# A change to a kernel

A Trainium2 kernel in Tile for eight cores. Each change is traced through the code before it is run; then its result is given, and at the end why.

## The inputs

From the reference program:

~~~python
D_MODEL = 1024
BATCH = 1
SEQ = 512
DEPTH = 2
SSM_HEAD_DIM = 64
SSM_HEADS = D_MODEL // SSM_HEAD_DIM
SSM_WIDTH = SSM_HEADS * SSM_HEAD_DIM
SSM_GROUPS = 2
SSM_STATE = 128
SSM_CONV = 7
SSM_CHUNK = 128
ATTN_HEAD_DIM = 64
ATTN_HEADS = D_MODEL // ATTN_HEAD_DIM
ATTN_KV_HEADS = ATTN_HEADS // 4
ATTN_WIDTH = ATTN_HEADS * ATTN_HEAD_DIM
KV_WIDTH = ATTN_KV_HEADS * ATTN_HEAD_DIM
WINDOW = 128
ATTN_BLOCK = 128
KEY_SPAN = ATTN_BLOCK + 2 * WINDOW
REL_BUCKETS = 32
REL_MAX_DIST = 128
MIX_WIDTH = SSM_WIDTH + ATTN_WIDTH
D_FF = 256 * ((8 * D_MODEL // 3 + 255) // 256)
FFN_CONV = 3
NORM_EPS = 1e-6
BC_WIDTH = SSM_GROUPS * SSM_STATE
CONV_CH = SSM_WIDTH + 2 * BC_WIDTH
Z_END = SSM_WIDTH
XBC_END = Z_END + CONV_CH
DT_END = XBC_END + 2 * SSM_HEADS
Q_END = DT_END + ATTN_WIDTH
K_END = Q_END + KV_WIDTH
IN_COLS = K_END + KV_WIDTH
kernel_name = "hymba_ssd_swa_convffn_encoder"
_drawn_inputs = setup_float32
def setup_float32(seed: int = 0) -> dict:
    key = jax.random.key(0)
    ks = jax.random.split(key, 20)
    f32 = jnp.float32
    def nrm(k, shape, scale):
        return jax.random.normal(k, shape, f32) * scale
    dt0 = jnp.exp(jax.random.uniform(ks[6], (DEPTH, 2, SSM_HEADS), f32,
                                     math.log(1e-3), math.log(1e-1)))
    return {
        "x": nrm(ks[0], (BATCH, SEQ, D_MODEL), 1.0),
        "rel_bias": nrm(ks[1], (REL_BUCKETS, ATTN_HEADS), 0.5),
        "norm1_w": 1.0 + nrm(ks[2], (DEPTH, D_MODEL), 0.05),
        "w_in": nrm(ks[3], (DEPTH, D_MODEL, IN_COLS), D_MODEL ** -0.5),
        "conv_w": nrm(ks[4], (DEPTH, SSM_CONV, CONV_CH), SSM_CONV ** -0.5),
        "conv_b": nrm(ks[5], (DEPTH, CONV_CH), 0.01),
        "dt_bias": dt0 + jnp.log(-jnp.expm1(-dt0)),
        "a_log": jnp.log(jax.random.uniform(ks[7], (DEPTH, 2, SSM_HEADS), f32, 1.0, 16.0)),
        "d_skip": 1.0 + nrm(ks[8], (DEPTH, SSM_HEADS), 0.1),
        "ssm_norm_w": 1.0 + nrm(ks[9], (DEPTH, SSM_WIDTH), 0.05),
        "attn_sink": nrm(ks[10], (DEPTH, ATTN_HEADS), 0.5),
        "w_out": nrm(ks[11], (DEPTH, MIX_WIDTH, D_MODEL), MIX_WIDTH ** -0.5),
        "norm2_w": 1.0 + nrm(ks[12], (DEPTH, D_MODEL), 0.05),
        "w_up": nrm(ks[13], (DEPTH, D_MODEL, 2 * D_FF), D_MODEL ** -0.5),
        "ffn_conv_w": nrm(ks[14], (DEPTH, FFN_CONV, D_FF), FFN_CONV ** -0.5),
        "ffn_conv_b": nrm(ks[15], (DEPTH, D_FF), 0.01),
        "w_down": nrm(ks[16], (DEPTH, D_FF, D_MODEL), D_FF ** -0.5),
        "final_norm_w": 1.0 + nrm(ks[17], (D_MODEL,), 0.05),
    }
def setup_float32(seed=0):
    import zlib
    import numpy as np
    out = dict(_drawn_inputs(seed))
    spreads = {}
    factors = {'conv_b': 3.829, 'attn_sink': 8.0, 'ffn_conv_b': 8.0}
    for name, (base, spread) in spreads.items():
        noise = np.random.default_rng([zlib.crc32(name.encode()), seed]).standard_normal(out[name].shape)
        drawn = base * np.exp(spread * noise) if base else spread * noise
        out[name] = __import__('jax').numpy.asarray(drawn.astype(out[name].dtype))
    for name, factor in factors.items():
        out[name] = (out[name] * factor).astype(out[name].dtype)
    return out
def setup_inputs():
    return {k: jnp.asarray(v).astype(jnp.bfloat16) for k, v in setup_float32(0).items()}
~~~

## The kernel

This version passes the check below. Parts that the changes do not touch are left out, as marked.

~~~python
from contextlib import ExitStack
import ml_dtypes
import numpy as np
import concourse.bass as bass
from concourse import mybir
A = mybir.ActivationFunctionType
O = mybir.AluOpType
X = mybir.AxisListType.X
BF = mybir.dt.bfloat16
F32 = mybir.dt.float32
EPS = 1e-6
GROUPS = [list(range(8))]
FT = ((0, 128), (128, 128), (256, 96))
NEG = -1.0e30
SYNC_DEP = mybir.DependencyInfo(mybir.DependencyClass.Sync, mybir.DependencyReason.DATA)
def input_shard_spec():
    e = ("core_a", "core_b", "hbm")
    return {
        "x": (None, None, e),
        "rel_bias": (None, e),
        "norm1_w": (None, e),
        "dt_bias": (None, None, e),
        "a_log": (None, None, e),
# ... lines 24 to 30 stand in the diff
        "final_norm_w": (e,),
    }
def _bucket(rel):
    n = abs(rel)
    if n < 8:
        b = n
    else:
        b = 8 + sum(n >= t for t in (12, 16, 23, 32, 46, 64, 91))
    return b + (16 if rel > 0 else 0)
def _constants():
    i = np.arange(128)
    ident = (i[:, None] == i[None, :]).astype(np.float32)
    anti = ident[::-1].copy()
# ... lines 44 to 48 left out
    cst = np.concatenate([ident, anti, tri, ones, tre, ones, maskf, maskb], axis=1)
# ... lines 50 to 58 left out
def _kernel(tc, ins, outs):
# ... lines 60 to 62 left out
    cst_d = nc.inline_tensor(cst_np, name="cst_tab")
# ... lines 64 to 66 left out
    pid = nc.sync.partition_id()
    grp = pid // 4
    kvh = pid // 2
    pid_a = nc.scalar.partition_id()
    grp_a = pid_a // 4
    pid_v = nc.vector.partition_id()
    with ExitStack() as es:
        cp = es.enter_context(tc.sbuf_pool(name="const", bufs=1))
        wp = es.enter_context(tc.sbuf_pool(name="wts", bufs=1))
        rp = es.enter_context(tc.sbuf_pool(name="recv", bufs=1))
        sp = es.enter_context(tc.sbuf_pool(name="work", bufs=1))
        s1 = es.enter_context(tc.sbuf_pool(name="work1", bufs=1))
        s2 = es.enter_context(tc.sbuf_pool(name="work2", bufs=2))
        s3 = es.enter_context(tc.sbuf_pool(name="work3", bufs=3))
        s4 = es.enter_context(tc.sbuf_pool(name="work4", bufs=4))
        pp = {t: es.enter_context(tc.psum_pool(name="ps_" + t, bufs=n)) for t, n in (("acc", 3), ("cum", 2), ("s", 3))}
        def psum(tag, shape=(128, 512), dt=F32):
            return pp[tag].tile(list(shape), dt, name=tag, tag=tag)
        def after(inst, earlier):
            tc.add_manual_dep(inst.ins, earlier.ins.name, SYNC_DEP, reason="start this load later")
        cst = cp.tile([128, 1536], BF, name="cst")
        oh = s3.tile([32, 512], BF, name="oh", tag="xp")
        band = s2.tile([2, 512], F32, name="band", tag="dg")
        ident = cst[:, 0:128]
        anti = cst[:, 128:256]
        tof = cst[:, 256:768]
        tob = cst[:, 768:1280]
        ones1 = cst[:, 384:385]
        onesf = cst[:, 384:512]
        maskf = cst[:, 1280:1408]
        maskb = cst[:, 1408:1536]
# ... lines 98 to 120 stand in the diff
        def load_wup(l):
            src = ins["w_up"][l, :, :].rearrange("(k p) c -> p k c", p=128)
            return [nc.sync.dma_start(out=W[l][3][:, :, 352 * u:352 * u + 352], in_=src[:, :, bass.ds(pid * 352 + 2816 * u, 352)]) for u in range(2)]
        def load_wdown(l):
            src = ins["w_down"][l, :, :].rearrange("(r f) c -> f r c", r=8)
# ... lines 126 to 140 stand in the diff
            ("cwx", ins["conv_w"][:, :, bass.ds(pid_a * 128, 128)], 14, 128),
            ("cwB", ins["conv_w"][:, :, bass.ds(grp_a * 128 + 1024, 128)], 14, 128),
            ("cwC", ins["conv_w"][:, :, bass.ds(grp_a * 128 + 1280, 128)], 14, 128),
            ("cbx", ins["conv_b"][:, bass.ds(pid_a * 128, 128)], 2, 128),
            ("cbB", ins["conv_b"][:, bass.ds(grp_a * 128 + 1024, 128)], 2, 128),
            ("cbC", ins["conv_b"][:, bass.ds(grp_a * 128 + 1280, 128)], 2, 128),
            ("sn", ins["ssm_norm_w"][:, :].rearrange("l (k p) -> l k p", p=128), 16, 128),
            ("fw0", ins["ffn_conv_w"][:, :, 0:128], 6, 128),
            ("fw1", ins["ffn_conv_w"][:, :, 128:256], 6, 128),
            ("fw2", ins["ffn_conv_w"][:, :, 256:352], 6, 96),
# ... lines 151 to 156 stand in the diff
            row += n
        smb = cp.tile([128, 24], BF, name="smb")
        for o, n, ap in (
            (0, 8, ins["dt_bias"][:, :, :].rearrange("a b c -> (a b c)")), (8, 8, ins["a_log"][:, :, :].rearrange("a b c -> (a b c)")),
            (16, 4, ins["attn_sink"][:, :].rearrange("a b -> (a b)")), (20, 4, ins["d_skip"][:, :].rearrange("a b -> (a b)")),
        ):
            nc.scalar.dma_start(out=smb[:, o:o + n], in_=ap.partition_broadcast(128))
        relb = cp.tile([32, 2], BF, name="relb")
# ... lines 165 to 229 stand in the diff
            for ti, nm in enumerate("BCx"):
                for j in range(7):
                    d = diag["c", l, nm, j] = dtile[l][:, 7 * ti + j, :]
                    nc.vector.tensor_scalar(d, ident, C("cw" + nm, l, j), None, O.mult)
            d = diag["d", l] = dtile[l][:, 21, :]
            nc.vector.tensor_scalar(d, ident, dcol[:, l:l + 1], None, O.mult)
        def build_ffn(l):
            for ti in range(3):
                for j in range(3):
                    d = diag["f", l, ti, j] = dtile[l][:, 22 + 3 * ti + j, :]
                    nc.vector.tensor_scalar(d, ident, C(f"fw{ti}", l, j), None, O.mult)
        def scale_wout(l):
            for k in range(8):
                nc.vector.tensor_scalar(W[l][2][:, k, :], W[l][2][:, k, :], C("sn", l, k), None, O.mult)
        def C(key, l, i=0, n=128):
# ... lines 245 to 259 stand in the diff
            sm = [128, 4, 4]
            d0 = s2.tile(sm, F32, name="d0")
            nc.vector.tensor_tensor(d0[:], pvv[:, :, 64:68], rcb.broadcast_to(sm), O.mult)
            nc.vector.tensor_tensor(d0[:], d0[:], smb[:, 4 * l:4 * l + 4].unsqueeze(1).broadcast_to(sm), O.add)
            ad = s2.tile(sm, F32, name="ad")
            nc.vector.scalar_tensor_tensor(ad[:], d0[:], -1.0, d0[:], O.mult, O.min)
            nc.scalar.activation(ad[:], ad[:], A.Exp)
            nc.scalar.activation(ad[:], ad[:], A.Ln, bias=1.0)
            dt = s2.tile(sm, F32, name="dt")
            nc.vector.scalar_tensor_tensor(dt[:], d0[:], 0.0, ad[:], O.max, O.add)
            lnd = s2.tile(sm, F32, name="lnd")
            nc.vector.tensor_scalar(lnd[:], dt[:], 1e-18, None, O.max)
            nc.scalar.activation(lnd[:], lnd[:], A.Ln)
            af = s2.tile(sm, F32, name="af")
            nc.vector.tensor_tensor(af[:], dt[:], aneg[:, 4 * l:4 * l + 4].unsqueeze(1).broadcast_to(sm), O.mult)
            ahl = s2.tile([128, 2, 4, 4], BF, name="ahl")
            nc.vector.tensor_copy(ahl[:, 0], af[:])
            nc.vector.tensor_tensor(ahl[:, 1], af[:], ahl[:, 0], O.subtract)
            pc = psum("cum", sm)
            for d, tri in ((0, tof[:, 0:128]), (1, tob[:, 0:128])):
                for q in range(2):
                    nc.tensor.matmul(pc[:, :, 2 * d:2 * d + 2], tri, ahl[:, q, :, 2 * d:2 * d + 2], start=q == 0, stop=False)
                for c in range(3):
                    for q in range(2):
                        nc.tensor.matmul(pc[:, c + 1:4, 2 * d:2 * d + 2], onesf,
                                         ahl[:, q, c:c + 1, 2 * d:2 * d + 2].broadcast_to([128, 3 - c, 2]),
                                         start=False, stop=c == 2 and q == 1)
            bia = s2.tile(sm, F32, name="bia")
# ... lines 288 to 297 stand in the diff
            def decay(h, d):
                hd = 2 * d + h
                to, mk = (tof, maskf) if d == 0 else (tob, maskb)
                sc = 1.0 if d == 0 else -1.0
                pcb = psum("cum")
                for c in range(4):
                    for q in range(2):
                        nc.tensor.matmul(pcb[:, 128 * c:512], ahl[:, q, c, hd:hd + 1].broadcast_to([128, 128]), to[:, 0:512 - 128 * c],
                                         start=c == 0 and q == 0, stop=c == 3 and q == 1)
                for i in range(4):
                    lo, hi = (128 * (i + 1), 512) if d == 0 else (0, 128 * i)
                    if lo < hi:
                        nc.scalar.activation(dec[:, h, i, lo:hi], pcb[:, lo:hi], A.Exp, scale=sc, bias=bia[:, i, hd:hd + 1])
                nc.tensor.matmul(pcb[:].rearrange("p (i f) -> p i f", i=4), ident, mk.unsqueeze(1).broadcast_to([128, 4, 128]),
                                 start=False, stop=True, skip_group_check=True)
                for i in range(4):
                    nc.scalar.activation(ddi[:, h, d, i, :], pcb[:, 128 * i:128 * i + 128], A.Exp, scale=sc, bias=bia[:, i, hd:hd + 1])
# ... lines 315 to 388 stand in the diff
                    nc.tensor.matmul(ps[:, 0:w], qT[hs, 128 * b:128 * b + 128], kT[hs, 128 * k0:128 * k1], start=True, stop=False)
                    nc.tensor.matmul(ps[:, 0:w], anti, brev[:, h, j0:j0 + w], start=False, stop=True)
                    nc.vector.reduce_max(mx[:, 0, b:b + 1], ps[:, 0:w], axis=X)
# ... lines 392 to 478 stand in the diff
                for d in ld(0):
                    after(d, st0)
            pst = psum("cum", (128, 128), BF)
            nc.tensor.transpose(pst[:], stg[:], ident)
            col = cp.tile([128, 128], F32, name="col")
            nc.vector.tensor_copy(col[:], pst[:])
            nc.scalar.preload_act_table_set("natural_log_exp_and_others")
            aneg = cp.tile([128, 8], F32, name="aneg")
            nc.scalar.activation(aneg[:], smb[:, 8:16], A.Exp)
            nc.vector.tensor_scalar(aneg[:], aneg[:], -1.0, None, O.mult)
            sink = cp.tile([128, 4], F32, name="sink")
            sink8 = cp.tile([128, 4], F32, name="sink8")
            nc.vector.tensor_copy(sink[:], smb[:, 16:20])
            nc.vector.tensor_scalar(sink8[:], smb[:, 16:20], 8.0, None, O.mult)
# ... lines 493 to 497 left out
            psb = psum("cum", (2, 512))
            nc.tensor.matmul(psb[:], relb[:], oh[:], start=True, stop=True)
            vec = s3.tile([2, 512], BF, name="vec", tag="xc")
            nc.vector.tensor_tensor(vec[:], psb[:], band[:], O.add)
            nc.gpsimd.dma_start(out=vec_d[:, :], in_=vec[:])
            brev = cp.tile([128, 2, 384], BF, name="brev")
            for h in range(2):
                v0 = vec_d[h, 0:384]
# ... lines 506 to 532 stand in the diff
~~~

## The check

Each version is built for the chip and then run in the instruction-level simulator with its race detector on. The run must end, and the outputs must be finite and agree with the reference within bounds. A version can fail by a data race, a semaphore race, a deadlock, NaN or inf, wrong values, a read of memory that it has not written, or a refusal by the build. The simulator fills memory that was never written with NaN and refuses most reads of bytes that still belong to an earlier tile. Tile gives a tile its slot at its first write; tiles of one tag take their slots in the order in which the code first writes them, while other ready work may be reordered; a deadlock over slots is found when the kernel is built.

## Change 1, to the kernel above

~~~diff
--- before.py
+++ after.py
@@ -24,7 +24,6 @@
         "d_skip": (None, e),
         "attn_sink": (None, e),
         "w_out": (None, None, e),
-        "norm2_w": (None, e),
         "ffn_conv_w": (None, None, e),
         "ffn_conv_b": (None, e),
         "w_down": (None, None, e),
@@ -98,23 +97,22 @@
         W = []
         for l in range(2):
             W.append((
-                wp.tile([128, 8, 836], BF, name=f"wi{l}"), wp.tile([128, 8, 32], BF, name=f"wdt{l}"),
+                wp.tile([128, 8, 772], BF, name=f"wi{l}"), wp.tile([128, 8, 32], BF, name=f"wdt{l}"),
                 wp.tile([128, 16, 128], BF, name=f"wo{l}"), wp.tile([128, 8, 704], BF, name=f"wu{l}"),
                 wp.tile([128, 3, 8, 128], BF, name=f"wd{l}"),
             ))
         def load_win(l):
             wi, wdt = W[l][0], W[l][1]
             src = ins["w_in"][l, :, :].rearrange("(k p) c -> p k c", p=128)
-            loads = [nc.sync.dma_start(out=wdt[:], in_=src[:, :, 2560:2592])]
+            loads = []
             for lo, n, off in (
-                (768, 64, kvh * 64 + 3872),
-                (128, 128, grp * 128 + 2048), (256, 128, grp * 128 + 2304), (0, 128, pid * 128 + 1024),
-                (640, 64, kvh * 64 + 3616), (704, 64, kvh * 64 + 3616), (512, 128, pid * 128 + 2592),
-                (384, 128, pid * 128),
+                (704, 64, kvh * 64 + 3872), (None, 32, 2560), (512, 128, pid * 128 + 2592), (640, 64, kvh * 64 + 3616),
+                (128, 128, grp * 128 + 2048), (256, 128, grp * 128 + 2304), (0, 128, pid * 128 + 1024), (384, 128, pid * 128),
             ):
-                loads.append(nc.sync.dma_start(out=wi[:, :, lo:lo + n], in_=src[:, :, bass.ds(off, n)]))
+                dst = wdt[:] if lo is None else wi[:, :, lo:lo + n]
+                loads.append(nc.sync.dma_start(out=dst, in_=src[:, :, bass.ds(off, n)]))
             for d in range(2):
-                nc.vector.tensor_copy(wi[:, :, 832 + 2 * d:834 + 2 * d], wdt[:, :, bass.ds(pid_v * 2 + 16 * d, 2)])
+                nc.vector.tensor_copy(wi[:, :, 768 + 2 * d:770 + 2 * d], wdt[:, :, bass.ds(pid_v * 2 + 16 * d, 2)])
             return loads
         def load_wout(l):
             return [nc.sync.dma_start(out=W[l][2][:], in_=ins["w_out"][l, :, :].rearrange("(k p) c -> p k c", p=128))]
@@ -126,15 +124,14 @@
             return [nc.sync.dma_start(out=W[l][4][0:n, j, :, :], in_=src[o:o + n, :, :]) for j, (o, n) in enumerate(FT)]
         xin = s3.tile([128, 4, 128], BF, name="xin", tag="qk")
         nc.sync.dma_start(out=xin[:], in_=ins["x"][0, :, :].rearrange("(t p) c -> p t c", p=128))
-        nc.scalar.dma_start(out=cst[:], in_=cst_d[:, :])
+        nc.scalar.dma_start(out=cst[:, 0:128], in_=cst_d[:, 0:128])
         stg0 = cp.tile([32, 128], BF, name="stg0")
         stg = cp.tile([128, 128], BF, name="stg")
         nc.vector.memset(stg0[:], 0.0)
         nc.vector.memset(stg[:], 0.0)
         nc.scalar.dma_start(out=stg0[0:2, :], in_=ins["norm1_w"][:, :])
-        nc.scalar.dma_start(out=stg0[2:4, :], in_=ins["norm2_w"][:, :])
-        nc.scalar.dma_start(out=stg0[4:5, :], in_=ins["final_norm_w"][:].unsqueeze(0))
         win0 = load_win(0)
+        nc.scalar.dma_start(out=cst[:, 128:1536], in_=cst_d[:, 128:1536])
         rows = {}
         row = 0
         for key, ap, n, width in (
@@ -151,6 +148,7 @@
             ("fb0", ins["ffn_conv_b"][:, 0:128], 2, 128),
             ("fb1", ins["ffn_conv_b"][:, 128:256], 2, 128),
             ("fb2", ins["ffn_conv_b"][:, 256:352], 2, 96),
+            ("n2", ins["norm2_w"][:, :].rearrange("l (k p) -> l k p", p=128), 16, 128),
         ):
             nc.scalar.dma_start(out=stg[row:row + n, 0:width], in_=ap)
             rows[key] = (row, n // 2)
@@ -165,65 +163,66 @@
         nc.scalar.dma_start(out=relb[:], in_=ins["rel_bias"][:, :])
         nc.scalar.dma_start(out=oh[:], in_=oh_d[:, :])
         nc.scalar.dma_start(out=band[:], in_=band_d[:, :])
+        fwb = cp.tile([128, 128], BF, name="fwb")
+        nc.scalar.dma_start(out=fwb[:], in_=ins["final_norm_w"][:].partition_broadcast(128))
         R = {}
-        for key, w in (("x", 520), ("at", 512), ("ss", 520), ("x2", 520), ("f0", 512), ("f1", 512), ("f2", 512), ("fin", 520)):
+        for key, w in (("x0", 256), ("x1", 256), ("xs", 8), ("at", 512), ("y0", 256), ("y1", 256), ("ys", 8),
+                       ("f0", 512), ("f1", 512), ("f20", 256), ("f21", 256), ("o0", 256), ("o1", 256), ("os0", 4), ("os1", 4)):
             R[key] = rp.tile([128, 8, w], BF, name="r" + key)
-        idf = cp.tile([128, 128], F32, name="idf")
-        nc.vector.tensor_copy(idf[:], ident)
-        onesff = cp.tile([128, 128], F32, name="onesff")
-        nc.vector.memset(onesff[:], 1.0)
         mhalf = cp.tile([128, 8], F32, name="mhalf")
         nc.vector.memset(mhalf[:], -0.5)
         psn = psum("cum", (128, 32), BF)
         nc.tensor.transpose(psn[:], stg0[:], ident[0:32, 0:32])
-        ncol = cp.tile([128, 8], F32, name="ncol")
-        nc.vector.tensor_copy(ncol[:], psn[:, 0:8])
-        xT = sp.tile([128, 512], F32, name="xT")
+        ncol = cp.tile([128, 2], F32, name="ncol")
+        nc.vector.tensor_copy(ncol[:], psn[:, 0:2])
         psx = psum("s", (128, 512), BF)
         for t in range(4):
             nc.tensor.transpose(psx[:, 128 * t:128 * t + 128], xin[:, t, :], ident)
-        nc.vector.tensor_copy(xT[:], psx[:])
+        xT = sp.tile([128, 512], F32, name="xT")
         cur = {}
         def gather(dst, src):
             cc = cur["cc"]
             s = cc.sems[cur["n"]]
             cur["n"] += 1
-            inc = cc.remote_dma_broadcast_einops(dst[:], src[:], remote_sem=s, repeat="R p f -> S p R f")
+            inc = cc.remote_dma_broadcast_einops(dst[:], src, remote_sem=s, repeat="R p f -> S p R f")
             cc.wait_inc(s, inc, acquire=[dst[:]])
             return cc.last_trigger
-        def put_stats(src, sq):
+        def half(ap, hf):
+            return ap[:, 256 * hf:256 * hf + 256]
+        def send_stats(dst, sq):
             ps = psum("cum", (128, 4))
             for t in range(4):
                 nc.tensor.matmul(ps[:, t:t + 1], sq[:, 128 * t:128 * t + 128], ones1, start=True, stop=True)
-            nc.vector.tensor_copy(src[:, 512:516], ps[:])
-            return nc.vector.tensor_tensor(src[:, 516:520], ps[:], src[:, 512:516], O.subtract)
-        def send_x(dst, norm_col):
-            src = s2.tile([128, 520], BF, name="xsrc", tag="xsrc")
-            sq = s2.tile([128, 512], BF, name="sq", tag="sq")
-            nc.vector.tensor_tensor(sq[:], xT[:], xT[:], O.mult)
-            nc.scalar.activation(src[:, 0:512], xT[:], A.Copy, scale=norm_col)
-            last = put_stats(src, sq)
-            gather(dst, src)
-            return last
-        def rstd_of(rt, n, groups=1):
-            st = rt[:, :, 512:520].rearrange("p (g r) (q t) -> p g t r q", q=2, g=groups)
+            st = s2.tile([128, 8], BF, name="st", tag="st")
+            nc.vector.tensor_copy(st[:, 0:4], ps[:])
+            nc.vector.tensor_tensor(st[:, 4:8], ps[:], st[:, 0:4], O.subtract)
+            gather(dst, st[:])
+        def rstd_of(rt, n, groups=1, w=4):
+            st = rt[:].rearrange("p (g r) (q t) -> p g t r q", q=2, g=groups)
+            m = w * groups
             v = s2.tile([128, 8], F32, name="var", tag="var")
             rc = s2.tile([128, 8], F32, name="rcol", tag="rcol")
-            w = 4 * groups
             for g in range(groups):
-                nc.vector.tensor_reduce(v[:, 4 * g:4 * g + 4], st[:, g], axis=mybir.AxisListType.XY, op=O.add)
-            nc.vector.tensor_scalar(v[:, 0:w], v[:, 0:w], 1.0 / n, EPS, O.mult, O.add)
-            nc.gpsimd.tensor_tensor(rc[:, 0:w], v[:, 0:w], mhalf[:, 0:w], O.pow)
+                nc.vector.tensor_reduce(v[:, w * g:w * g + w], st[:, g], axis=mybir.AxisListType.XY, op=O.add)
+            nc.vector.tensor_scalar(v[:, 0:m], v[:, 0:m], 1.0 / n, EPS, O.mult, O.add)
+            nc.gpsimd.tensor_tensor(rc[:, 0:m], v[:, 0:m], mhalf[:, 0:m], O.pow)
             return rc
-        def rowbc(rc, name):
-            dg = s2.tile([128, 4, 128], F32, name="dg", tag="dg")
-            for t in range(4):
-                nc.vector.tensor_scalar(dg[:, t, :], idf[:], rc[:, t:t + 1], None, O.mult)
-            ps = psum("cum")
-            nc.tensor.matmul(ps[:], onesff[:], dg[:].rearrange("p t f -> p (t f)"), start=True, stop=True)
-            rb = sp.tile([128, 512], F32, name=name, tag=name)
-            nc.scalar.activation(rb[:], ps[:], A.Copy)
-            return rb
+        def rowbc(rc, name, groups=1):
+            hl = s2.tile([128, 2, 8], BF, name="hl", tag="hl")
+            m = 4 * groups
+            cur["mark"] = nc.vector.tensor_copy(hl[:, 0, 0:m], rc[:, 0:m])
+            nc.vector.tensor_tensor(hl[:, 1, 0:m], rc[:, 0:m], hl[:, 0, 0:m], O.subtract)
+            res = []
+            for g in range(groups):
+                ps = psum("cum")
+                for t in range(4):
+                    for q in range(2):
+                        nc.tensor.matmul(ps[:, 128 * t:128 * t + 128], hl[:, q, 4 * g + t:4 * g + t + 1].broadcast_to([128, 128]), ident,
+                                         start=q == 0, stop=q == 1)
+                rb = sp.tile([128, 512], F32, name=f"{name}{g}", tag=f"rb{g}")
+                nc.scalar.activation(rb[:], ps[:], A.Copy)
+                res.append(rb)
+            return res
         diag = {}
         dtile = [wp.tile([128, 31, 128], BF, name=f"diag{l}") for l in range(2)]
         def build_conv(l):
@@ -245,15 +244,28 @@
             r, per = rows[key]
             r += l * per + i
             return col[0:n, r:r + 1]
+        def scale_wup(l):
+            for k in range(8):
+                nc.vector.tensor_scalar(W[l][3][:, k, :], W[l][3][:, k, :], C("n2", l, k), None, O.mult)
         def layer(l):
             wi, wdt, wo, wu, wd = W[l]
-            rt = R["x"]
-            rc = rstd_of(rt, 1024)
-            pv = psum("acc")
-            for t in range(4):
+            rx = (R["x0"], R["x1"])
+            pv, pq, pk = psum("acc"), psum("acc"), psum("acc")
+            for hf in range(2):
+                for t in range(2 * hf, 2 * hf + 2):
+                    for k in range(8):
+                        nc.tensor.matmul(pv[:, 68 * t:68 * t + 68], rx[hf][:, k, 128 * (t % 2):128 * (t % 2) + 128], wi[:, k, 704:772],
+                                         start=k == 0, stop=k == 7)
                 for k in range(8):
-                    nc.tensor.matmul(pv[:, 68 * t:68 * t + 68], rt[:, k, 128 * t:128 * t + 128], wi[:, k, 768:836], start=k == 0, stop=k == 7)
-            rb = rowbc(rc, "rb")
+                    nc.tensor.matmul(half(pq, hf), wi[:, k, 512:640], rx[hf][:, k, :], start=k == 0, stop=k == 7)
+                for k in range(8):
+                    nc.tensor.matmul(half(pk, hf), wi[:, k, 640:704].unsqueeze(1).broadcast_to([128, 2, 64]), rx[hf][:, k, :],
+                                     start=k == 0, stop=k == 7)
+            rc = rstd_of(R["xs"], 1024)
+            (rb,) = rowbc(rc, "rb")
+            if l == 0:
+                for d in load_win(1) + load_wout(1):
+                    after(d, cur["mark"])
             pvv = pv[:, 0:272].rearrange("p (t c) -> p t c", c=68)
             vt = s1.tile([128, 4, 64], BF, name="vt")
             rcb = rc[:, 0:4].unsqueeze(2)
@@ -288,10 +300,15 @@
             nc.vector.tensor_tensor(bia[:, :, 0:2], lnd[:, :, 0:2], pc[:, :, 0:2], O.subtract)
             nc.vector.tensor_tensor(bia[:, :, 2:4], lnd[:, :, 2:4], pc[:, :, 2:4], O.add)
             nc.vector.tensor_tensor(vt[:], pvv[:, :, 0:64], rcb.broadcast_to([128, 4, 64]), O.mult)
+            qT = s3.tile([128, 512], BF, name="qT", tag="qk")
+            kT = s3.tile([128, 512], BF, name="kT", tag="qk")
+            nc.vector.tensor_tensor(qT[:], pq[:], rb[:], O.mult)
+            nc.vector.tensor_tensor(kT[:], pk[:], rb[:], O.mult)
             def proj(lo):
                 ps = psum("acc")
-                for k in range(8):
-                    nc.tensor.matmul(ps[:], wi[:, k, lo:lo + 128], rt[:, k, 0:512], start=k == 0, stop=k == 7)
+                for hf in range(2):
+                    for k in range(8):
+                        nc.tensor.matmul(half(ps, hf), wi[:, k, lo:lo + 128], rx[hf][:, k, :], start=k == 0, stop=k == 7)
                 return ps
             dec = sp.tile([128, 2, 4, 512], BF, name="dec")
             ddi = sp.tile([128, 2, 2, 4, 128], BF, name="ddi")
@@ -315,74 +332,22 @@
                 if d == 1:
                     for i in range(4):
                         nc.gpsimd.tensor_tensor(dec[:, h, i, 128 * i:128 * i + 128], ddi[:, h, 0, i, :], ddi[:, h, 1, i, :], O.add)
-            pconv = {}
-            def conv(nm, lo):
+            xps = {}
+            def conv_in(nm, lo):
                 ps = proj(lo)
-                xp = s3.tile([128, 520], BF, name="xp", tag="xp")
+                xp = xps[nm] = s3.tile([128, 520], BF, name="xp", tag="xp")
                 nc.gpsimd.memset(xp[:, 0:4], 0.0)
                 nc.gpsimd.memset(xp[:, 516:520], 0.0)
                 nc.vector.tensor_tensor(xp[:, 4:516], ps[:], rb[:], O.mult)
-                ps2 = pconv[nm] = psum("s")
-                for j in range(7):
-                    nc.tensor.matmul(ps2[:], diag["c", l, nm, j], xp[:, 1 + j:513 + j], start=j == 0, stop=j == 6)
-            conv("B", 128)
-            decay(0, 0)
-            decay(0, 1)
-            conv("C", 256)
-            decay(1, 0)
-            decay(1, 1)
-            conv("x", 0)
-            psz = proj(384)
-            zr = s1.tile([128, 512], BF, name="zr")
-            nc.vector.tensor_tensor(zr[:], psz[:], rb[:], O.mult)
-            nc.scalar.preload_act_table_set("silu_and_others")
-            xc = {}
-            for nm in "BCx":
-                xc[nm] = s3.tile([128, 512], BF, name="xc", tag="xc")
-                nc.scalar.activation(xc[nm][:], pconv[nm][:], A.Silu, bias=C("cb" + nm, l))
-            nc.scalar.activation(zr[:], zr[:], A.Silu)
-            nc.scalar.preload_act_table_set("exp_and_others")
-            qT = s3.tile([128, 512], BF, name="qT", tag="qk")
-            kT = s3.tile([128, 512], BF, name="kT", tag="qk")
-            psq = proj(512)
-            nc.vector.tensor_tensor(qT[:], psq[:], rb[:], O.mult)
-            psk = proj(640)
-            nc.vector.tensor_tensor(kT[:], psk[:], rb[:], O.mult)
-            cbs = sp.tile([128, 4, 512], BF, name="cbs")
-            for i in range(4):
-                ps = psum("cum")
-                nc.tensor.matmul(ps[:], xc["B"][:, 128 * i:128 * i + 128], xc["C"][:], start=True, stop=True)
-                if i % 2:
-                    nc.scalar.activation(cbs[:, i, :], ps[:], A.Copy)
-                else:
-                    nc.vector.tensor_copy(cbs[:, i, :], ps[:])
-                nc.vector.tensor_tensor(dec[:, :, i, :], dec[:, :, i, :], cbs[:, i:i + 1, :].broadcast_to([128, 2, 512]), O.mult)
-            pxt = psum("cum", (128, 4, 128), BF)
-            for i in range(4):
-                nc.tensor.transpose(pxt[:, i, :], xc["x"][:, 128 * i:128 * i + 128], ident)
-            xtok = s1.tile([128, 4, 128], BF, name="xtok")
-            nc.vector.tensor_copy(xtok[:], pxt[:])
-            py = psum("acc")
-            nc.tensor.matmul(py[:], diag["d", l], xc["x"][:], start=True, stop=True)
-            for i in range(4):
-                for h in range(2):
-                    nc.tensor.matmul(py[64 * h:64 * h + 64, :], xtok[:, i, 64 * h:64 * h + 64], dec[:, h, i, :], start=False, stop=True,
-                                     skip_group_check=True)
-            ysrc = s2.tile([128, 520], BF, name="ysrc", tag="xsrc")
-            nc.vector.tensor_tensor(ysrc[:, 0:512], py[:], zr[:], O.mult)
-            ysq = s2.tile([128, 512], BF, name="ysq", tag="sq")
-            nc.vector.tensor_tensor(ysq[:], ysrc[:, 0:512], ysrc[:, 0:512], O.mult)
-            ystat = put_stats(ysrc, ysq)
-            gather(R["ss"], ysrc)
             atT = s3.tile([128, 512], BF, name="atT", tag="qk")
-            po = psum("acc")
-            for h in range(2):
+            spans = [(max(0, b - 1), min(4, b + 2)) for b in range(4)]
+            att = {}
+            def scores(h):
                 hs = slice(64 * h, 64 * h + 64)
                 hc = 2 * l + h
                 mx = s2.tile([128, 4, 4], F32, name="mx", tag="mx")
-                blk = []
-                for b in range(4):
-                    k0, k1 = max(0, b - 1), min(4, b + 2)
+                att[h] = (mx, [])
+                for b, (k0, k1) in enumerate(spans):
                     w = 128 * (k1 - k0)
                     j0 = 128 * (k0 - b + 1)
                     ps = psum("s")
@@ -392,87 +357,212 @@
                     nc.vector.tensor_scalar(mx[:, 1, b:b + 1], mx[:, 0, b:b + 1], sink8[:, hc:hc + 1], -0.125, O.max, O.mult)
                     pe = s4.tile([128, 384], BF, name="pe", tag="pe")
                     nc.scalar.activation(pe[:, 0:w], ps[:, 0:w], A.Exp, bias=mx[:, 1, b:b + 1], scale=0.125, accum_out=mx[:, 2, b:b + 1])
-                    blk.append((b, k0, w, pe))
+                    att[h][1].append((b, k0, w, pe))
                 nc.scalar.activation(mx[:, 3, :], mx[:, 1, :], A.Exp, bias=sink[:, hc:hc + 1])
+            def weigh(h, po):
+                hs = slice(64 * h, 64 * h + 64)
+                mx, blk = att[h]
                 rs = s2.tile([128, 2, 4], F32, name="rs", tag="rs")
                 nc.vector.tensor_tensor(rs[:, 0, :], mx[:, 2, :], mx[:, 3, :], O.add)
                 nc.vector.reciprocal(rs[:, 1, :], rs[:, 0, :])
                 for b, k0, w, pe in blk:
                     nc.vector.tensor_scalar(pe[:, 0:w], pe[:, 0:w], rs[:, 1, b:b + 1], None, O.mult)
-                    pt = psum("cum", (128, 384), BF)
+                    pt = psum("s", (128, 384), BF)
                     for i in range(w // 128):
                         nc.tensor.transpose(pt[:, 128 * i:128 * i + 128], pe[:, 128 * i:128 * i + 128], ident)
                     pts = s2.tile([128, 384], BF, name="pts", tag="pts")
-                    if b % 2:
-                        nc.scalar.activation(pts[:, 0:w], pt[:, 0:w], A.Copy)
-                    else:
-                        nc.vector.tensor_copy(pts[:, 0:w], pt[:, 0:w])
+                    nc.vector.tensor_copy(pts[:, 0:w], pt[:, 0:w])
                     for i in range(w // 128):
                         nc.tensor.matmul(po[hs, 128 * b:128 * b + 128], vt[:, k0 + i, :], pts[:, 128 * i:128 * i + 128],
                                          start=i == 0, stop=i == w // 128 - 1)
+            decay(0, 0)
+            scores(0)
+            conv_in("B", 128)
+            decay(0, 1)
+            conv_in("C", 256)
+            po = psum("acc")
+            weigh(0, po)
+            scores(1)
+            conv_in("x", 0)
+            decay(1, 0)
+            weigh(1, po)
             nc.vector.tensor_copy(atT[:], po[:])
-            gather(R["at"], atT)
+            gather(R["at"], atT[:])
+            decay(1, 1)
+            psz = proj(384)
+            zr = s1.tile([128, 512], BF, name="zr")
+            nc.vector.tensor_tensor(zr[:], psz[:], rb[:], O.mult)
             nc.scalar.preload_act_table_set("silu_and_others")
+            xc = {}
+            for nm in "BCx":
+                ps = psum("s")
+                for j in range(7):
+                    nc.tensor.matmul(ps[:], diag["c", l, nm, j], xps[nm][:, 1 + j:513 + j], start=j == 0, stop=j == 6)
+                xc[nm] = s3.tile([128, 512], BF, name="xc", tag="xc")
+                nc.scalar.activation(xc[nm][:], ps[:], A.Silu, bias=C("cb" + nm, l))
+            pxt = psum("s", (128, 4, 128), BF)
+            for i in range(4):
+                nc.tensor.transpose(pxt[:, i, :], xc["x"][:, 128 * i:128 * i + 128], ident)
+            xtok = s1.tile([128, 4, 128], BF, name="xtok")
+            nc.vector.tensor_copy(xtok[:], pxt[:])
+            py = psum("acc")
+            ysrc = s2.tile([128, 512], BF, name="ysrc", tag="xsrc")
+            ysq = s2.tile([128, 512], BF, name="ysq", tag="sq")
+            cbs = sp.tile([128, 4, 512], BF, name="cbs")
+            for hf in range(2):
+                hh = slice(256 * hf, 256 * hf + 256)
+                for i0 in (0, 2):
+                    ps = psum("cum", (128, 2, 256))
+                    for i in (0, 1):
+                        nc.tensor.matmul(ps[:, i, :], xc["B"][:, 128 * (i0 + i):128 * (i0 + i) + 128], half(xc["C"], hf), start=True, stop=True)
+                    nc.scalar.activation(cbs[:, i0:i0 + 2, hh], ps[:], A.Copy)
+                    for h in range(2):
+                        nc.vector.tensor_tensor(dec[:, h, i0:i0 + 2, hh], dec[:, h, i0:i0 + 2, hh], cbs[:, i0:i0 + 2, hh], O.mult)
+                if hf == 0:
+                    nc.scalar.activation(zr[:], zr[:], A.Silu)
+            for hf in range(2):
+                hh = slice(256 * hf, 256 * hf + 256)
+                nc.tensor.matmul(py[:, hh], diag["d", l], half(xc["x"], hf), start=True, stop=True)
+                for i in range(4):
+                    for h in range(2):
+                        nc.tensor.matmul(py[64 * h:64 * h + 64, hh], xtok[:, i, 64 * h:64 * h + 64], dec[:, h, i, hh], start=False, stop=True,
+                                         skip_group_check=True)
+                nc.vector.tensor_tensor(ysrc[:, hh], py[:, hh], zr[:, hh], O.mult)
+                gather(R[f"y{hf}"], ysrc[:, hh])
+                nc.scalar.activation(ysq[:, hh], ysrc[:, hh], A.Square)
+            send_stats(R["ys"], ysq)
+            pC = psum("acc")
+            for k in range(8):
+                nc.tensor.matmul(pC[:], wo[:, 8 + k, :], R["at"][:, k, :], start=k == 0, stop=k == 7)
+            nc.vector.tensor_tensor(xT[:], xT[:], pC[:], O.add)
+            pA, pB = psum("s"), psum("s")
+            for hf in range(2):
+                ry = R[f"y{hf}"]
+                for p, o in ((pA, 0), (pB, 4)):
+                    for k in range(o, o + 4):
+                        nc.tensor.matmul(half(p, hf), wo[:, k, :], ry[:, k, :], start=k == o, stop=k == o + 3)
+            r0, r1 = rowbc(rstd_of(R["ys"], 512, 2), "ry", 2)
+            xb = s2.tile([128, 512], BF, name="xb", tag="xsrc")
+            sq = s2.tile([128, 512], BF, name="sq", tag="sq")
+            for hf in range(2):
+                nc.vector.tensor_tensor(half(r0, hf), half(pA, hf), half(r0, hf), O.mult)
+                nc.vector.tensor_tensor(half(r1, hf), half(pB, hf), half(r1, hf), O.mult)
+                nc.vector.tensor_tensor(half(r0, hf), half(r0, hf), half(xT, hf), O.add)
+                nc.vector.tensor_tensor(half(xb, hf), half(r0, hf), half(r1, hf), O.add)
+                gather(rx[hf], half(xb, hf))
+                nc.scalar.activation(half(sq, hf), half(xb, hf), A.Square)
+            send_stats(R["xs"], sq)
+            nc.vector.tensor_tensor(xT[:], r0[:], r1[:], O.add)
             if l == 0:
-                for d in load_win(1) + load_wout(1) + load_wup(1) + load_wdown(1):
-                    after(d, ystat)
-            rat, rss = R["at"], R["ss"]
-            pA, pB, pC = psum("s"), psum("s"), psum("acc")
-            for k in range(4):
-                nc.tensor.matmul(pA[:], wo[:, k, :], rss[:, k, 0:512], start=k == 0, stop=k == 3)
-            for k in range(4):
-                nc.tensor.matmul(pB[:], wo[:, 4 + k, :], rss[:, 4 + k, 0:512], start=k == 0, stop=k == 3)
-            rcg = rstd_of(rss, 512, 2)
-            r0 = rowbc(rcg[:, 0:4], "rb0")
-            r1 = rowbc(rcg[:, 4:8], "rb1")
-            nc.vector.tensor_tensor(r0[:], pA[:], r0[:], O.mult)
-            nc.vector.tensor_tensor(r1[:], pB[:], r1[:], O.mult)
-            nc.vector.tensor_tensor(xT[:], xT[:], r0[:], O.add)
-            nc.vector.tensor_tensor(xT[:], xT[:], r1[:], O.add)
-            for k in range(8):
-                nc.tensor.matmul(pC[:], wo[:, 8 + k, :], rat[:, k, :], start=k == 0, stop=k == 7)
-            nc.vector.tensor_tensor(xT[:], xT[:], pC[:], O.add)
-            send_x(R["x2"], ncol[:, 2 + l:3 + l])
-            if l == 0:
+                nc.gpsimd.tensor_scalar(xTn[:], xT[:], ncol[:, 1:2], None, O.mult)
                 build_conv(1)
                 build_ffn(1)
                 scale_wout(1)
-            rt2 = R["x2"]
-            rb2 = rowbc(rstd_of(rt2, 1024), "rb")
+                scale_wup(1)
+            else:
+                xk = sp.tile([128, 4, 128], F32, name="xk", tag="xTn")
+                idf = s2.tile([128, 128], F32, name="idf", tag="dg")
+                nc.vector.tensor_copy(idf[:], ident)
+            pg = [psum("acc") for _ in range(3)]
+            for hf in range(2):
+                for j, (o, n) in enumerate(FT):
+                    for k in range(8):
+                        nc.tensor.matmul(half(pg[j], hf)[0:n, :], wu[:, k, o:o + n], rx[hf][:, k, :], start=k == 0, stop=k == 7)
+            rcx = rstd_of(R["xs"], 1024)
+            (rb2,) = rowbc(rcx, "rb")
+            if l == 0:
+                for d in load_wup(1) + load_wdown(1):
+                    after(d, cur["mark"])
             rbb = sp.tile([128, 512], BF, name="rbb")
             nc.vector.tensor_copy(rbb[:], rb2[:])
+            gps, sgs = [], []
             for j, (o, n) in enumerate(FT):
-                pg, pu = psum("acc"), psum("s")
-                for k in range(8):
-                    nc.tensor.matmul(pg[0:n, :], wu[:, k, o:o + n], rt2[:, k, 0:512], start=k == 0, stop=k == 7)
-                for k in range(8):
-                    nc.tensor.matmul(pu[0:n, :], wu[:, k, 352 + o:352 + o + n], rt2[:, k, 0:512], start=k == 0, stop=k == 7)
                 gp = s3.tile([128, 520], BF, name="gp", tag="xp")
                 nc.gpsimd.memset(gp[:, 0:4], 0.0)
                 nc.gpsimd.memset(gp[:, 516:520], 0.0)
-                nc.vector.tensor_tensor(gp[0:n, 4:516], pg[0:n, :], rb2[0:n, :], O.mult)
+                nc.vector.tensor_tensor(gp[0:n, 4:516], pg[j][0:n, :], rb2[0:n, :], O.mult)
+                gps.append(gp)
+            pus = []
+            for j, (o, n) in enumerate(FT):
+                pu = psum("s")
+                pus.append(pu)
+                for hf in range(2):
+                    for k in range(8):
+                        nc.tensor.matmul(half(pu, hf)[0:n, :], wu[:, k, 352 + o:352 + o + n], rx[hf][:, k, :], start=k == 0, stop=k == 7)
                 pc2 = psum("cum")
                 for t in range(3):
-                    nc.tensor.matmul(pc2[0:n, :], diag["f", l, j, t][0:n, 0:n], gp[0:n, 3 + t:515 + t], start=t == 0, stop=t == 2)
+                    nc.tensor.matmul(pc2[0:n, :], diag["f", l, j, t][0:n, 0:n], gps[j][0:n, 3 + t:515 + t], start=t == 0, stop=t == 2)
                 sg = s3.tile([128, 512], BF, name="sg", tag="xc")
                 nc.scalar.activation(sg[0:n, :], pc2[0:n, :], A.Silu, bias=C(f"fb{j}", l, 0, n))
                 nc.vector.tensor_tensor(sg[0:n, :], sg[0:n, :], rbb[0:n, :], O.mult)
                 fa = s3.tile([128, 512], BF, name="fa", tag="qk")
                 if n < 128:
                     nc.gpsimd.memset(fa[n:128, :], 0.0)
-                nc.vector.tensor_tensor(fa[0:n, :], pu[0:n, :], sg[0:n, :], O.mult)
-                gather(R[f"f{j}"], fa)
+                if j < 2:
+                    nc.vector.tensor_tensor(fa[0:n, :], pu[0:n, :], sg[0:n, :], O.mult)
+                    gather(R[f"f{j}"], fa[:])
+                else:
+                    for hf in range(2):
+                        nc.vector.tensor_tensor(half(fa, hf)[0:n], half(pu, hf)[0:n], half(sg, hf)[0:n], O.mult)
+                        gather(R[f"f2{hf}"], half(fa, hf))
+            pd = psum("acc")
             if l == 0:
                 nc.scalar.preload_act_table_set("natural_log_exp_and_others")
-            pd = psum("acc")
-            for j, (o, n) in enumerate(FT):
-                for k in range(8):
-                    nc.tensor.matmul(pd[:], wd[0:n, j, k, :], R[f"f{j}"][0:n, k, :], start=j == 0 and k == 0, stop=j == 2 and k == 7)
-            nc.vector.tensor_tensor(xT[:], xT[:], pd[:], O.add)
-        all_r = [R[k][:] for k in ("x", "at", "ss", "x2", "f0", "f1", "f2")]
-        with tc.collective(replica_groups=GROUPS, shared_outs=all_r, sems=7) as cc:
+                for j, (o, n) in enumerate(FT[0:2]):
+                    for k in range(8):
+                        nc.tensor.matmul(pd[:], wd[0:n, j, k, :], R[f"f{j}"][0:n, k, :], start=j == 0 and k == 0, stop=False)
+                xs = s2.tile([128, 512], BF, name="xs", tag="xsrc")
+                sq = s2.tile([128, 512], BF, name="sq", tag="sq")
+                for hf in range(2):
+                    for k in range(8):
+                        nc.tensor.matmul(half(pd, hf), wd[0:96, 2, k, :], R[f"f2{hf}"][0:96, k, :], start=False, stop=k == 7)
+                    nc.vector.scalar_tensor_tensor(half(xs, hf), half(pd, hf), ncol[:, 1:2], half(xTn, hf), O.mult, O.add)
+                    gatherx.append((rx[hf], half(xs, hf)))
+                    nc.vector.tensor_tensor(half(xT, hf), half(xT, hf), half(pd, hf), O.add)
+                    nc.scalar.activation(half(sq, hf), half(xT, hf), A.Square)
+                gatherx.append((R["xs"], sq))
+            else:
+                for t in range(4):
+                    pk2 = psum("s", (128, 128))
+                    nc.tensor.transpose(pk2[:], xT[:, 128 * t:128 * t + 128], idf[:])
+                    nc.vector.tensor_copy(xk[:, t, :], pk2[:])
+                pd4 = pd[:].rearrange("p (t c) -> p t c", t=4)
+                for j, (o, n) in enumerate(FT[0:2]):
+                    for t in range(4):
+                        for k in range(8):
+                            nc.tensor.matmul(pd4[:, t, :], R[f"f{j}"][0:n, k, 128 * t:128 * t + 128], wd[0:n, j, k, :],
+                                             start=j == 0 and k == 0, stop=False, skip_group_check=True)
+                for hf in range(2):
+                    for t in range(2):
+                        for k in range(8):
+                            nc.tensor.matmul(pd4[:, 2 * hf + t, :], R[f"f2{hf}"][0:96, k, 128 * t:128 * t + 128], wd[0:96, 2, k, :],
+                                             start=False, stop=k == 7, skip_group_check=True)
+                    hs = slice(2 * hf, 2 * hf + 2)
+                    nc.vector.tensor_tensor(xk[:, hs], xk[:, hs], pd4[:, hs], O.add)
+                    fsrc = s2.tile([128, 2, 128], BF, name="fsrc", tag="xsrc")
+                    nc.vector.tensor_tensor(fsrc[:], xk[:, hs], fwb[:].unsqueeze(1).broadcast_to([128, 2, 128]), O.mult)
+                    gather(R[f"o{hf}"], fsrc[:].rearrange("p t c -> p (t c)"))
+                    sq = s2.tile([128, 2, 128], BF, name="sq", tag="sq")
+                    ss = s2.tile([128, 2], F32, name="ss", tag="rs")
+                    for t in range(2):
+                        nc.scalar.activation(sq[:, t, :], xk[:, 2 * hf + t, :], A.Square, accum_out=ss[:, t:t + 1])
+                    st = s2.tile([128, 4], BF, name="st", tag="st")
+                    nc.vector.tensor_copy(st[:, 0:2], ss[:])
+                    nc.vector.tensor_tensor(st[:, 2:4], ss[:], st[:, 0:2], O.subtract)
+                    gather(R[f"os{hf}"], st[:])
+        gatherx = []
+        xTn = sp.tile([128, 512], F32, name="xTn", tag="xTn")
+        all_r = [R[k][:] for k in ("x0", "x1", "xs", "at", "y0", "y1", "ys", "f0", "f1", "f20", "f21")]
+        with tc.collective(replica_groups=GROUPS, shared_outs=all_r, sems=14) as cc:
             cur["cc"], cur["n"] = cc, 0
-            st0 = send_x(R["x"], ncol[:, 0:1])
+            xs = s2.tile([128, 512], BF, name="xs", tag="xsrc")
+            sq = s2.tile([128, 512], BF, name="sq", tag="sq")
+            for hf in range(2):
+                st0 = nc.vector.tensor_scalar(half(xs, hf), half(psx, hf), ncol[:, 0:1], None, O.mult)
+                gather(R[f"x{hf}"], half(xs, hf))
+            nc.vector.tensor_copy(xT[:], psx[:])
+            nc.vector.tensor_tensor(sq[:], xT[:], xT[:], O.mult)
+            send_stats(R["xs"], sq)
             for d in win0[4:]:
                 after(d, st0)
             for ld in (load_wout, load_wup, load_wdown):
@@ -506,27 +596,19 @@
                 nc.gpsimd.dma_start(out=brev[:, h, :], in_=bass.AP(v0.tensor, v0.offset, [[1, 128], [1, 384]]))
             build_ffn(0)
             scale_wout(0)
+            scale_wup(0)
             layer(0)
-        with tc.collective(replica_groups=GROUPS, shared_outs=all_r + [R["fin"][:]], sems=8) as cc:
+        with tc.collective(replica_groups=GROUPS, shared_outs=all_r + [R[k][:] for k in ("o0", "o1", "os0", "os1")], sems=18) as cc:
             cur["cc"], cur["n"] = cc, 0
-            send_x(R["x"], ncol[:, 1:2])
+            for hf in range(2):
+                gather(*gatherx[hf])
+            send_stats(*gatherx[2])
             layer(1)
-            fsrc = s2.tile([128, 520], BF, name="xsrc", tag="xsrc")
-            fx = s3.tile([128, 512], BF, name="fx", tag="qk")
-            sq = s2.tile([128, 512], BF, name="sq", tag="sq")
-            nc.scalar.activation(fx[:], xT[:], A.Copy, scale=ncol[:, 4:5])
-            nc.vector.tensor_tensor(sq[:], xT[:], xT[:], O.mult)
-            pf = psum("s", (128, 512), BF)
-            for t in range(4):
-                nc.tensor.transpose(pf[:, 128 * t:128 * t + 128], fx[:, 128 * t:128 * t + 128], ident)
-            nc.vector.tensor_copy(fsrc[:, 0:512], pf[:])
-            put_stats(fsrc, sq)
-            gather(R["fin"], fsrc)
-            rc = rstd_of(R["fin"], 1024)
-            for t in range(4):
-                ob = s2.tile([128, 8, 128], BF, name="ob", tag="dg")
-                if t % 2:
-                    nc.scalar.activation(ob[:], R["fin"][:, :, 128 * t:128 * t + 128], A.Copy, scale=rc[:, t:t + 1])
-                else:
-                    nc.vector.tensor_scalar(ob[:], R["fin"][:, :, 128 * t:128 * t + 128], rc[:, t:t + 1], None, O.mult)
-                nc.sync.dma_start(out=out[0, 128 * t:128 * t + 128, :], in_=ob[:].rearrange("p r d -> p (r d)"))
+            for hf in range(2):
+                rc = rstd_of(R[f"os{hf}"], 1024, 1, 2)
+                for t in range(2):
+                    ob = s2.tile([128, 8, 128], BF, name="ob", tag="dg")
+                    nc.vector.tensor_scalar(ob[:, 0:5], R[f"o{hf}"][:, 0:5, 128 * t:128 * t + 128], rc[:, t:t + 1], None, O.mult)
+                    nc.scalar.activation(ob[:, 5:8], R[f"o{hf}"][:, 5:8, 128 * t:128 * t + 128], A.Copy, scale=rc[:, t:t + 1])
+                    r = 256 * hf + 128 * t
+                    nc.sync.dma_start(out=out[0, r:r + 128, :], in_=ob[:].rearrange("p r d -> p (r d)"))
~~~

### Trace

1. Hunks in order.
   - Spec: `norm2_w` leaves `input_shard_spec`.
   - `W`: `wi` shrinks to 772 columns; `load_win` reorders its loads, the k columns are no longer duplicated, and dt goes to 768..771.
   - `cst` load split at column 128; `stg0` holds only `norm1_w`; new rows `("n2", ..., 16, 128)` in `stg`; new `fwb`.
   - `R` becomes fifteen receive tiles; `idf` and `onesff` leave `cp`; `ncol` is `[128, 2]`.
   - `gather`, `send_stats`, `rstd_of`, `rowbc` rewritten (tags `st`, `hl`, `rb0`, `rb1`; PSUM `cum`).
   - New `scale_wup`; `layer` works in halves; `load_win(1) + load_wout(1)` and `load_wup(1) + load_wdown(1)` move to two places.
   - Attention moves ahead of the SSM part; `xps`, `att`, `po` live longer.
   - FFN: `pg` is a list of three; the f2 gather is in halves; the layer 1 tail is token-major.
   - Collectives: 14 and 18 semaphores, `gatherx`, `xTn`/`xk` sharing a tag, `scale_wup(0)` before `layer(0)`.

2. `wi` columns. Loads cover x 0..127, B 128..255, C 256..383, z 384..511, q 512..639, k 640..703, v 704..767; the copies fill 768+2d..769+2d, which ends at 771. `wi[:, k, 704:772]` is 68 wide: v at 0..63, dt at 64..67, which matches `pvv[:, :, 64:68]`. The k weights are read as `wi[:, k, 640:704].unsqueeze(1).broadcast_to([128, 2, 64])`, giving 128 stationary columns, the same pair of copies that the two removed loads made. Closed.

3. Staging rows. Convolution weights take 14*3 = 42, biases 2*3 = 6 (48), `sn` 16 (64), `fw` 18 (82), `fb` 6 (88), `n2` 16 (104), within the 128 rows of `stg`. `rows["n2"]` has `n // 2` = 8 per layer, so `C("n2", l, k)` with k up to 7 is in range. `norm2_w` is viewed as l, 8, 128, so it must be the full 1024; leaving the shard spec places it with `ssm_norm_w`, which is read the same way. Closed. `stg0` is still memset before its transpose, and `psn[:, 0:2]` is norm1 for layers 0 and 1.

4. Semaphores. In the first collective: x0, x1, xs (3); at (4); y0, y1, ys (7); x0, x1, xs again (10); f0, f1, f20, f21 (14). `sems=14` agrees. In the second the same fourteen plus o0, os0, o1, os1 make 18. `sems=18` agrees. Layer 0's end sends nothing; it appends to `gatherx`, which is sent inside the second collective. Closed.

5. Is `R["x0"]` overwritten by a peer while a core still projects from it? The second gather into `rx[hf]` carries `xb`, which depends on `rstd_of(R["ys"], ...)`, so on every peer's ys. Each peer's ys follows its `ysrc`, which follows `zr` (`proj(384)`), and B, C, x projections through `xc`. The q and k products end in `atT`; `pv` ends in `vt` and the decay biases feeding `dec`. TensorE matmuls complete in program order by the Trainium skill's page on TensorE, so these reads precede the send. A peer's `rstd_of(R["xs"])` read feeds `rb`, which feeds the same `zr`. Data order closes it.

6. PSUM slots. `acc` (3): pv, pq, pk; then B, C, po, x, z, py, pC, three pg, pd. pv, pq and pk end at `vt`, `qT`, `kT`; `po` stays for `weigh(0)` to `atT` with x's projection in another slot. `s` (3): psx, scores, pt, the three conv outputs, pxt, pA and pB, three pu, then pk2 in layer 1's tail. pA and pB are released by the r0, r1 products before the pu tiles. `cum` (2): `rowbc` with two groups takes two in turn. No cycle appears.

7. SBUF tags. `xp` (3): oh, then the three conv inputs, then three gp; the conv matmuls release the former before the latter. `qk` (3): xin, qT, kT, atT, fa. `xc` (3): vec, B, C, x, then sg; `xc["x"]` is last read by `diag["d", l]`'s matmul, before the FFN. `xTn` (bufs 1): `xTn` is written in layer 0 and last read in its tail; `xk` first written in layer 1's tail. `dg` (2): band, idf, ob. All close in code order.

8. Residual arithmetic. `xT` gains pC; r0 = pA*r0 + xT, xb = r0 + r1, and `xT = r0 + r1`. `xTn = xT * ncol[:, 1:2]`, and the tail computes pd*ncol1 + xTn = (xT + pd)*norm1 of layer 1, as required. The GpSimd operands `xT`, `ncol`, `xTn` are all SBUF. Closed.

9. The norm2 fold. `send_x` had applied `ncol[:, 2 + l:3 + l]`; now `scale_wup` multiplies `W[l][3][:, k, :]` in place. Who fills `W[l][3]` before it is read?
   - l = 0: `for ld in (load_wout, load_wup, load_wdown)` runs `ld(0)` near the opening of the first collective; `scale_wup(0)` stands after `scale_wout(0)`. Written first. Closed.
   - l = 1: in `layer(0)`, after `rowbc(rc, "rb")`, only `load_win(1) + load_wout(1)` are issued. Then, after `xT` is updated, comes `build_conv(1)`, `build_ffn(1)`, `scale_wout(1)`, `scale_wup(1)`. Only later, after `(rb2,) = rowbc(rcx, "rb")`, comes `for d in load_wup(1) + load_wdown(1)`.

10. Following that. At the trip k = 0, `nc.vector.tensor_scalar(W[l][3][:, k, :], W[l][3][:, k, :], C("n2", l, k), ...)` reads 704 columns of `wu1`. Could an earlier writer exist? `wu1` is its own name in `wp` with one slot, and beside the scale itself the only printed writer is `load_wup(1)`, called once. Could dependency tracking move the load ahead? The load comes later in code, so it is a write after the scale's read and write of the same bytes and is ordered behind them; `after(d, cur["mark"])` delays it further. So all eight trips read bytes nothing has written.

11. Consequence. The simulator fills such bytes with NaN, and the scale reads never-written memory. The later load overwrites all 704 columns (two halves of 352), so layer 1's up projection would then use unscaled weights, with norm2 for layer 1 lost. That second effect is about 5 percent noise per channel and appears later. `scale_wout(1)` has no such fault: `load_wout(1)` precedes it.

12. Remaining places. Tail of layer 1: `pd4[:, t, :]` groups start at j = 0, k = 0 for each t on disjoint columns; a later `start` clears the bank's bits but not data, and t = 0's j = 1 matmuls come after t = 3's start. By the Trainium skill's page on PSUM, a matmul without the first flag overwrites where the bit is clear. For t = 0 at j = 0 all eight k finish, then t = 1's start clears t = 0's bits, so t = 0's j = 1, k = 0 would overwrite the j = 0 sum, if `start` sets that first flag on a whole-bank region. The layer 0 tail's `half(pd, hf)` continues one start over all 512 columns and does not have this. So the final output would also lose part of the f0 contribution in layer 1, a second fault but met later, in the second collective.

13. Weighing. The unwritten read of `wu1` is certain on every schedule and is met first, in layer 0. The PSUM bit clearing and the lost norm2 give wrong values only in layer 1. The forecast is a read of never-written memory at `scale_wup(1)`.

Verdict before the run: it reads memory that it has not written, or goes out of bounds (chance of passing: 2 in 100).

### Result

The version was refused by the build.

~~~text
AssertionError: matmul: the stationary operand (lhsT) lowers to [[6176, 128], [0, 2], [1, 64]], which must be a [K, M] pattern with exactly one free dimension (got 3 dims including the partition dim); slice or rearrange lhsT so its free dims merge (the compiler back end: "RHS AP can only have one free dimension")
~~~

## Trying a fix

The stationary operand of the k projection, `wi[:, k, 640:704].unsqueeze(1).broadcast_to([128, 2, 64])`, lowers to the message's pattern: a wi row is 8 * 772 = 6176, then [0, 2] repeats the 64 columns [1, 64]. Steps 0 and 1 cannot merge, so two free dimensions remain where one is allowed. The change brought this in by dropping the second k load. Each copy of k needs its own 64-column matmul, into partitions 0..63 and 64..127, as `py` and `po` are written; this keeps the narrower wi. No other printed stationary operand has two free dimensions. Two faults behind it, found by steps 9 to 12, are mended too: `scale_wup(1)` must follow `load_wup(1)`, and only the first matmul into `pd4` may start, because each start clears the bank's bits.

~~~diff
--- before.py
+++ after.py
@@ -259,7 +259,8 @@
                 for k in range(8):
                     nc.tensor.matmul(half(pq, hf), wi[:, k, 512:640], rx[hf][:, k, :], start=k == 0, stop=k == 7)
-                for k in range(8):
-                    nc.tensor.matmul(half(pk, hf), wi[:, k, 640:704].unsqueeze(1).broadcast_to([128, 2, 64]), rx[hf][:, k, :],
-                                     start=k == 0, stop=k == 7)
+                for u in range(2):
+                    for k in range(8):
+                        nc.tensor.matmul(pk[64 * u:64 * u + 64, 256 * hf:256 * hf + 256], wi[:, k, 640:704], rx[hf][:, k, :],
+                                         start=k == 0, stop=k == 7)
             rc = rstd_of(R["xs"], 1024)
             (rb,) = rowbc(rc, "rb")
@@ -459,5 +460,4 @@
                 build_ffn(1)
                 scale_wout(1)
-                scale_wup(1)
             else:
                 xk = sp.tile([128, 4, 128], F32, name="xk", tag="xTn")
@@ -522,4 +522,5 @@
                     nc.scalar.activation(half(sq, hf), half(xT, hf), A.Square)
                 gatherx.append((R["xs"], sq))
+                scale_wup(1)
             else:
                 for t in range(4):
@@ -532,5 +533,5 @@
                         for k in range(8):
                             nc.tensor.matmul(pd4[:, t, :], R[f"f{j}"][0:n, k, 128 * t:128 * t + 128], wd[0:n, j, k, :],
-                                             start=j == 0 and k == 0, stop=False, skip_group_check=True)
+                                             start=j == 0 and t == 0 and k == 0, stop=False, skip_group_check=True)
                 for hf in range(2):
                     for t in range(2):
~~~

Each k matmul now has 64 contiguous stationary columns, and the two copies lie in different quadrants, so neither start clears the other's bits. No tile, slot or semaphore is added. Layer 1's up weights are scaled after both halves have loaded, and `pd4` keeps its earlier sums. The build stopped early, so later faults may be hidden: above all layer 0's `pd`, one group begun over 512 columns and stopped by halves, and the sends of sliced sources. Chance of passing: 50 in 100.

The patched version stopped with an error in the simulator.

~~~text
concourse.bass_interp.WorkerFailure: Worker process crashed during simulation: 2 (exit code 1), 4 (exit code 1), 6 (exit code 1), 7 (exit code 1)
Worker 2 raised RuntimeError: I-1217: start=False matmul into acc_1186 outside an open accumulation group in that PSUM bank (none started, already stopped, or the data belongs to another group): missing start=True?
(The other workers' errors are in this exception's `raised`, and on stderr.)
~~~

### A second try, on top of the first

The first try's faults are gone: the build accepts every operand and the run reaches a fault that they hid. In layer 0's tail one matmul into `pd[:]` starts a group over 512 columns. The `f20` matmuls into half 0 end with `stop=k == 7`, which closes the bank's group. After three instructions on half 0, `half(pd, 1)` goes on with `start=False` and finds no open group. Counting instructions and tiles from `pd` as 1186 (1 table load, 16 matmuls, `xs`, `sq`, 8 matmuls, 3 others) puts that matmul at 1217, the message's number. The change brought this in by splitting the last sum into halves. Each half needs a group started and stopped over its own columns, both open together, hence in two banks. No other unskipped group stops on a part and goes on.

~~~diff
--- before.py
+++ after.py
@@ -508,16 +508,19 @@
             pd = psum("acc")
             if l == 0:
+                pds = (pd, psum("acc"))
                 nc.scalar.preload_act_table_set("natural_log_exp_and_others")
                 for j, (o, n) in enumerate(FT[0:2]):
-                    for k in range(8):
-                        nc.tensor.matmul(pd[:], wd[0:n, j, k, :], R[f"f{j}"][0:n, k, :], start=j == 0 and k == 0, stop=False)
+                    for hf in range(2):
+                        for k in range(8):
+                            nc.tensor.matmul(half(pds[hf], hf), wd[0:n, j, k, :], half(R[f"f{j}"][0:n, k, :], hf),
+                                             start=j == 0 and k == 0, stop=False)
                 xs = s2.tile([128, 512], BF, name="xs", tag="xsrc")
                 sq = s2.tile([128, 512], BF, name="sq", tag="sq")
                 for hf in range(2):
                     for k in range(8):
-                        nc.tensor.matmul(half(pd, hf), wd[0:96, 2, k, :], R[f"f2{hf}"][0:96, k, :], start=False, stop=k == 7)
-                    nc.vector.scalar_tensor_tensor(half(xs, hf), half(pd, hf), ncol[:, 1:2], half(xTn, hf), O.mult, O.add)
+                        nc.tensor.matmul(half(pds[hf], hf), wd[0:96, 2, k, :], R[f"f2{hf}"][0:96, k, :], start=False, stop=k == 7)
+                    nc.vector.scalar_tensor_tensor(half(xs, hf), half(pds[hf], hf), ncol[:, 1:2], half(xTn, hf), O.mult, O.add)
                     gatherx.append((rx[hf], half(xs, hf)))
-                    nc.vector.tensor_tensor(half(xT, hf), half(xT, hf), half(pd, hf), O.add)
+                    nc.vector.tensor_tensor(half(xT, hf), half(xT, hf), half(pds[hf], hf), O.add)
                     nc.scalar.activation(half(sq, hf), half(xT, hf), A.Square)
                 gatherx.append((R["xs"], sq))
~~~

Each half now has its own bank: one start at j = 0, k = 0 and one stop after its `f2` matmuls, with its reads after that stop. The second tile fits, since the three `pg` tiles are released by the `gp` products and `acc` has three slots. Layer 1's tail, which skips the group check, and the second collective may not have run yet, so a value error or a race there could still show. Chance of passing: 72 in 100.

The patched version passed the check.

The pass confirms that the build takes the narrower operand and that the patched halves keep their groups. The patched version was not run on a chip. The first try's hunks mend the refused operand and, by the code, the early scale and the `pd4` starts; no run tested the `scale_wup(1)` and `pd4` hunks alone. "The first try's faults are gone" says too much: its run showed only that the build takes the operands, and it stopped before layer 1's `pd4`. The `pd` hunks of the second try satisfy the simulator's group check and leave the sums the same. "Each half needs" is too strong: `py` goes on after its stops with `skip_group_check=True`. The patch gives up the single k matmul per step, the 512-column `pd` matmul and one more `acc` slot.

## Why change 1 failed

The rule comes from the build's message: `lhsT` must be `[K, M]` with exactly one free dimension. The kernel before the change kept it because `proj(640)` read two loaded copies of the k columns as a plain slice of 128.

The run showed a second rule: a matmul with `start=False` must find an open accumulation group in its bank, or carry `skip_group_check=True`. For an unskipped matmul into all 128 partitions, as here, a stop on part of the columns ends the group for the bank. This is the simulator's bookkeeping: by the Trainium skill's page on PSUM, the last-matmul flag leaves the bits set, so half 1 would still have added.

On a chip. The build refuses this version, so no program exists and nothing reaches a chip.

The trace in hindsight. Step 2 went wrong. It closed the broadcast because it gives "128 stationary columns, the same pair of copies", checking values and width but never the operand's shape. It also speaks of two removed loads; only the load at 704 was removed, and the one at 640 stays. The other broadcast stationaries, such as `ahl[:, q, c, hd:hd + 1].broadcast_to([128, 128])`, have one free dim with step 0, and the three-dim `mk` broadcast is a moving operand, so neither vouched for this one.

Step 12 compared the layer 0 tail with layer 1's only by which bits a start clears. That much holds, but it did not ask where `stop=k == 7` on half 0 leaves the group for half 1, and the first try's run stopped there. The first try's forecast had named that place as the main risk and left it unpatched.

Step 13 ranked `scale_wup(1)` first, but the assertion stops the build. Steps 9 to 11 still read the code correctly: the scale precedes `load_wup(1)`. Step 12's loss of the f0 sums for t = 0 to 2 follows if `start` sets `first_mm`, which clears the bits of the whole bank. Neither fault was run by itself; the patched version moves the scale behind the loads and starts `pd4` once.

To carry over. When a matmul's stationary operand becomes a broadcast or rearranged view, write out its step and count pairs and check that the free dims merge into one. Matching values and a width of 128 do not show that. When an accumulation is split into parts, follow the start and stop of each part through the bank as well as the bits.
